# A change to a kernel

A Trainium2 kernel in raw Bass. Each change is traced through the code before it is run; then its result is given, and at the end why.

## The inputs

From the reference program:

~~~python
D_MODEL = 1024
BATCH = 1
SEQ = 256
DEPTH = 1
ATT_Q_HEADS = 8
ATT_KV_HEADS = 2
ATT_HEAD_DIM = 64
WINDOW = 128
ATT_BLOCK = 128
GLA_HEADS = 4
GLA_DK = 64
GLA_DV = 128
GLA_GATE_RANK = 16
GLA_GATE_NORMALIZER = 16.0
GLA_CHUNK = 64
N_EXPERTS = 32
TOP_K = 4
D_EXPERT = 1024
SWIGLU_LIMIT = 7.0
SWIGLU_ALPHA = 1.702
MOE_BLOCK = 128
NORM_EPS = 1e-6
ATT_WIDTH = ATT_Q_HEADS * ATT_HEAD_DIM
ATT_KV_WIDTH = ATT_KV_HEADS * ATT_HEAD_DIM
GLA_K_WIDTH = GLA_HEADS * GLA_DK
GLA_V_WIDTH = GLA_HEADS * GLA_DV
MIX_WIDTH = ATT_WIDTH + GLA_V_WIDTH
IN_SPLITS = (ATT_WIDTH, ATT_KV_WIDTH, ATT_KV_WIDTH, GLA_K_WIDTH, GLA_K_WIDTH, GLA_V_WIDTH, GLA_V_WIDTH, GLA_GATE_RANK)
IN_WIDTH = 2 * ATT_WIDTH + 2 * ATT_KV_WIDTH + 2 * GLA_K_WIDTH + 2 * GLA_V_WIDTH + GLA_GATE_RANK - ATT_WIDTH
HEAD_DIM = 64
NSA_HEADS = 4
NSA_W = NSA_HEADS * HEAD_DIM
NSA_CMP_LEN = 32
NSA_CMP_STRIDE = 16
NSA_CMP_HIDDEN = 256
NSA_SEL_BLOCK = 64
NSA_TOPN = 16
NSA_WINDOW = 512
MOBA_HEADS = 4
BIG = 1e9
def setup_inputs(seed=0):
    out = dict(first_inputs(seed))
    for name, value in second_inputs(seed + 1).items():
        if name != "x":
            out[name + "_2"] = value
    for name, value in third_inputs(seed + 2).items():
        if name != "x":
            out[name + "_3"] = value
    return out
def setup_inputs(seed=0):
    import zlib
    import numpy as np
    out = dict(_drawn_inputs(seed))
    spreads = {}
    factors = {'g_post_mix': 2.821,
     'g_post_ffn': 5.619,
     'sinks': 3.042,
     'b_mlp1': 4.62,
     'b_mlp2': 5.574,
     'c_3': 8.0,
     'w_ada_3': 8.0,
     'b_ada_3': 8.0,
     'norm1_3': 8.0,
     'norm2_3': 8.0,
     'w_in_3': 8.0,
     'w_ret_o_3': 8.0,
     'q_norm_3': 8.0,
     'kv_norm_3': 8.0,
     'w_uq_3': 8.0,
     'w_ukv_3': 8.0,
     'w_mla_o_3': 8.0,
     'w_out_3': 8.0,
     'w_grp_3': 8.0,
     'b_grp_3': 64.0,
     'w_exp_3': 8.0,
     'b_exp_3': 64.0,
     'w1_3': 8.0,
     'w3_3': 8.0,
     'w2_3': 8.0,
     'final_norm_3': 7.933}
    for name, (base, spread) in spreads.items():
        noise = np.random.default_rng([zlib.crc32(name.encode()), seed]).standard_normal(out[name].shape)
        drawn = base * np.exp(spread * noise) if base else spread * noise
        out[name] = __import__('jax').numpy.asarray(drawn.astype(out[name].dtype))
    for name, factor in factors.items():
        out[name] = (out[name] * factor).astype(out[name].dtype)
    return out
~~~

## The kernel

This version passes the check below. Parts that the changes do not touch are left out, as marked.

~~~python
from contextlib import ExitStack
import numpy as np
import concourse.bass as bass
from concourse import mybir
F32 = mybir.dt.float32
ALU = mybir.AluOpType
ACT = mybir.ActivationFunctionType
AX = mybir.AxisListType
P = 128
S = 256
NT = S // P
D = 1024
KT = D // P
# ... lines 14 to 22 left out
BANK = 512
# ... lines 24 to 26 left out
C1 = 32
STRIPS1 = 4
PASSES = E1 + TOP1 * S // C1
# ... lines 30 to 84 left out
    same = np.arange(P)[:, None] // BLK == np.arange(P // BLK)[None, :]
# ... lines 86 to 107 left out
    at, out = [0] * SLOTS, []
# ... lines 109 to 113 left out
def build(nc, I, out, rel_scratch):
    first, end, first_slab, release = product_plan()
    landed = landed_plan()
    with ExitStack() as ctx:
# ... lines 118 to 124 left out
        HTY = sb("HTY", [P, SLAB])
        HT = HTY[:, 0:KT * S].rearrange("p (k s) -> p k s", k=KT)
        Y = HTY[:, KT * S:].rearrange("p (a d) -> p a d", a=NT)
# ... lines 128 to 139 left out
        diag, same = sb("diag", [P, P]), sb("same", [P, P // BLK])
# ... lines 141 to 151 left out
        ps = ctx.enter_context(nc.psum_tensor("ps", [P, 8, BANK], F32))
# ... lines 153 to 158 left out
        def carve(base, *shape):
            n = int(np.prod(shape))
            assert base + n <= 13312, (base, shape)
            return shaped(scr[:, base:base + n], shape)
        b_router, b_route3 = rows[:, 0:32], rows[:, 32:68]
        qn_row, kvn_row = rows[:, 128:512], rows[:, 512:768]
        gla_norm, sinks = rows[:, 768:896], rows[:, 896:904]
        conv_g, conv_b, hgrn_g = rows[:, 1024:1280], rows[:, 1280:1536], rows[:, 1536:1792]
        iota = rows[:, 1792:1792 + NIOTA]
        cvec = shaped(cols[:, 0:16], (2, KT))
        b_gate = cols[:, 16:18]
        conv_bias = cols[:, 18:20]
        tab = cols[0:33, 24:32]
        cmp_pe = shaped(cols[:, 32:64], (2, 16))
        csil = shaped(cols[:, 64:80], (2, KT))
        var, std, rstd = stat[:, 64:80], stat[:, 80:96], stat[:, 96:112]
        moment = stat[:, 0:64]
        bnst = stat[:, 128:140]
        att_stat = [{n: stat[:, 144 + 32 * b + 4 * i:148 + 32 * b + 4 * i]
                     for i, n in enumerate(("max", "shift", "sum", "inv", "sink"))} for b in range(2)]
        relv = Y[0:8, 1, 0:BANK]
        onehot = Y[0:33, 1, BANK:2 * BANK]
        slab_landed = [sem(f"slab_landed{i}") for i in range(SLOTS)]
        product_ready, product_free = sem("product_ready"), sem("product_free")
        consts_landed, first_landed = sem("consts_landed"), sem("first_landed")
        vec_landed = [sem(f"vec_landed{i}") for i in range(GVSLOTS)]
        vec_used = sem("vec_used")
        zeros_ready = sem("zeros_ready")
        rel_stored, rel_landed = sem("rel_stored"), sem("rel_landed")
        moe1_params_landed = sem("moe1_params_landed")
        block2_params_landed, tables_landed = sem("block2_params"), sem("tables")
        x_landed, stored = sem("x_landed"), sem("stored")
        dve_step, act_step = sem("dve_step"), sem("act_step")
        var_ready, std_ready = sem("var_ready"), sem("std_ready")
        cond_ready, h1_ready, loglog_ready = (sem(n) for n in ("cond_ready", "h1_ready", "loglog_ready"))
        mix_ready, h2_ready, route_shift, route_exp, gates_ready = (sem(n) for n in (
            "mix_ready", "h2_ready", "route_shift", "route_exp", "gates_ready"))
        m1 = {n: sem("m1_" + n) for n in (
            "counted", "listed", "masked", "pick", "pick_back", "gather", "slots_read", "turn_tokens", "gather_read", "back", "back_read",
            "up", "up_read", "glu", "sig", "hidden", "turn", "turn_read", "gates_turned", "gates_read", "down_begun", "down", "down_read",
            "scatter", "sum", "sum_read", "step")}
        m1_slab_used = [sem(f"m1_slab_used{j}") for j in range(3)]
        m1_landed = [sem(f"m1_landed{i}") for i in range(6)]
        m1_row_landed = sem("m1_row_landed")
        m3 = {n: sem("m3_" + n) for n in (
            "counted", "listed", "masked", "pick", "pick_back", "gather", "gather_read", "up", "sil", "hidden", "turn",
            "turn_read", "down", "down_read", "back", "back_read", "sum", "sum_read", "step")}
        m3_landed = [sem(f"m3_landed{i}") for i in range(6)]
        x1_ready, blocks_ready, conv_gated, conv_ready, convln_ready, keep_ready, log_ready = (sem(n) for n in (
            "x1_ready", "blocks_ready", "conv_gated", "conv_ready", "convln_ready", "keep_ready", "log_ready"))
        y2_ready, relu_ready, x2_ready, u1_ready, cq_ready, rope_ready = (sem(n) for n in (
            "y2_ready", "relu_ready", "x2_ready", "u1_ready", "cq_ready", "rope_ready"))
        ret_scores, ret_decayed, ret_out, ret_copied, ret_ready, mlarope_ready = (sem(n) for n in (
            "ret_scores", "ret_decayed", "ret_out", "ret_copied", "ret_ready", "mlarope_ready"))
        ret_gated, merge_ready, u2_ready, final_ready, mla_ready, convsilu_ready = (sem(n) for n in (
            "ret_gated", "merge_ready", "u2_ready", "final_ready", "mla_ready", "convsilu_ready"))
        att = {n: sem("att_" + n) for n in (
            "scores", "scores_read", "shift", "probs", "turned", "turned_copied", "out", "out_read", "sink")}
        lin = {n: sem("lin_" + n) for n in (
            "cum", "qdiff", "qexp", "queries", "kexp", "keys", "keys_used", "ddiff", "dexp", "sub", "diag", "diag_used", "tiles",
            "merged", "out", "read")}
        sS, sP, sPT = carve(6400, 4, S), carve(7424, 4, S), carve(8448, 2, 4, P)
        BIASR, BIASCR, flip = carve(6400, 8, S), carve(8448, NT, 4, NCMP), carve(8704, P)
        ada_bias = [scr[0:6 * D // P, col:col + P] for col in (6144, 5120)]
        ada_quarters = carve(6272, P), carve(5248, P)
        Q1, AV = carve(0, 4, S), carve(1024, NT, P)
        GQ, GK = carve(1280, 2, S), carve(1792, 2, S)
        GVV, GG = carve(2304, NT, BANK), carve(3328, NT, BANK)
        GA, GZ, GL, CUM = carve(4352, S), carve(4608, 2, S), carve(5120, 2, S), carve(5632, 2, S)
        b1row = scr[:, 0:BANK]
# ... lines 229 to 235 stand in the diff
        rcur, gcur = carve(5760, NT), carve(5762, NT)
        EPASS, ESTEPS, EMORE = carve(5764, E1), carve(5796, S // C1), carve(3392, E1, S // C1)
        OFFSET1, START1, PASSED1 = carve(3648, PASSES + 2), carve(3714, PASSES + 2), carve(7084, PASSES + 2, E1)
        WORK = carve(3780, END1)
        gatesT = scr[0:E1, 5804:6060]
        b2row = scr[0:E1, 6060:7084]
        m1_slabs = [shaped(ring[:, j, :], (2, 2 * F1)) for j in range(3)] + [
            MOD[:, 1:5, :].rearrange("p (k m) d -> p k (m d)", k=2), shaped(HTY[:, :], (4, D)), carve(9216, 4, D)]
        GLA_KD = carve(10496, 2, 2, S)
        LQ = carve(6400, 2, NBLK, BLK)
        GLA_AT = carve(12032, 4, S), carve(4608, 4, P)
        GLA_LD, HG_LD = carve(10496, 2, PART, S), carve(5376, 2, PART, S)
        flat_h = H.rearrange("p a d -> p (a d)")
        QS, LQS = shaped(flat_h[:, 0:768], (2, 3, 2, NBLK * PART)), shaped(flat_h[:, 768:1152], (2, 3, NBLK, PART))
        OFFS = shaped(flat_h[:, 1152:1280], (4, P // BLK, PART))
        KS = shaped(HTY[:, 0:1536], (3, 2, S))
        Q2, QM = carve(0, 2, S), carve(512, 2, S)
        VS, VW, VM = carve(1024, NT, 64), carve(1152, NT, 64), carve(1280, NT, S)
        GN = carve(1792, NT, 12)
        KCT, BLOCKS, CHID = carve(1824, 2, S), carve(2336, 2, 16, NCMP), carve(2816, 2, 2, NCMP)
        VC = carve(2880, 64)
        CMID = carve(12032, 2, P)
        cmp_b1 = [scr[32 * (kv + 1):32 * (kv + 1) + 1, 13056:13312] for kv in range(2)]
        cw2, pww = carve(12288, 2, 2, 64), carve(12544, 2, S)
        convrow = scr[0:CONVW, 13056:13312]
        convw = carve(2944, 2, 32)
        CA, CG, CACC = carve(3520, 2, CONVW - 1 + S), carve(4096, 2, S), carve(4608, 2, S)
        CTOK, CSIL = carve(3520, NT, S), carve(4608, 2, S)
        QH, FH, IH, GH = carve(9472, 2, S), carve(9984, 2, S), carve(10496, NT, S), carve(11008, NT, S)
        HCUM, HLOG = carve(11520, 2, S), carve(4096, 2, S)
        ONSA = carve(12032, 4, 64)
        HG_KD, LQ2 = carve(0, 2, 2, S), carve(1024, 2, NBLK, BLK)
        HG_AT = carve(1824, 4, S), carve(3520, 4, P)
        FFT = carve(0, 32, S)
        RQ, RK = carve(0, 8, S), carve(2048, 8, S)
        RV, RG = carve(4096, NT, D), carve(6144, NT, D)
        RTMP = carve(8192, 2, 4, S)
        RT = carve(8192, 4, 2, S)
        CQ, CKV, KPE = carve(10240, NT, 384), carve(11008, NT, S), carve(11520, 2, S)
        CQT, CKVT = carve(12032, 3, S), carve(12800, 2, S)
        MG1, MG2 = carve(0, NT, D), MOD[:, 0:2, :]
        QNT, QPE, KNT, VV = carve(0, 8, S), carve(2048, 2, 4, S), carve(4096, 8, S), carve(9472, NT, D)
        YM = carve(0, NT, D)
        LR, LE = carve(0, NT, 36), carve(72, NT, 36)
        GE, MASK3 = carve(144, NT, E3), carve(208, NT, E3)
        LOGITS3, CHOSEN3 = carve(272, NT, 49), carve(370, NT, 49)
        INGROUP, BEST3 = carve(468, NT, 38), carve(544, NT, 38)
        TOPG, TOPE = carve(620, NT, 8), carve(636, NT, 8)
        GSEL, GPEN = carve(652, NT, G3), carve(660, NT, G3)
        MASKED3 = carve(668, 3 * E3)
        EPLACE3 = carve(764, NT, E3)
        QCOUNT, QSTEPS, QMORE = carve(828, QUADS), carve(836, S // C3), carve(844, QUADS, S // C3)
        PASSED, START3 = carve(908, PASSES3 + 2, QUADS), carve(1116, PASSES3 + 2)
        OFFSET3, WORK3 = carve(1142, PASSES3 + 2), carve(1168, WORK_COLUMNS - COUNT3)
        rcur3, gcur3 = carve(1203, NT, JOBS), carve(1211, NT, JOBS)
        PICK3, PICKG3 = carve(1280, NT, SLOTS3), carve(1536, NT, SLOTS3)
        PT3 = carve(1792, S)
        XG3, hT3 = carve(5120, KT, SLOTS3), carve(6144, 2, SLOTS3)
        sil3, aS3 = carve(6400, F3), carve(6656, F3)
        YS3 = carve(6912, D)
        m3_slabs = [shaped(v.rearrange("p k n -> p (k n)"), (2, KT, F3)) for v in m1_slabs[0:4]] + [
            shaped(v.rearrange("p k n -> p (k n)"), (4, D)) for v in m1_slabs[4:]]
        units = []
        def unit(kind, tile, group, nk, width):
            units.append((kind, tile, group, nk, width))
        for t in range(NT):
            for grp in range(2):
                unit("window", t, grp, P * (t + 1), 64)
        for t in range(NT):
# ... lines 305 to 344 left out
        def _(sp):
# ... lines 346 to 371 left out
            def expert_slab(e, j):
                sp.dma_start(m1_slabs[j], I["w_mlp1"][0][e][2 * P * j:2 * P * (j + 1), :].rearrange("(p k) n -> p k n", p=P)).then_inc(m1_landed[j], 16)
# ... lines 374 to 407 left out
            for half in range(2):
                load(s, slot(s, KT, 64, 2560)[:, :, 32 * half:32 * half + 32],
                     kpn(w3[:, 4736 + 32 * (1 - half):4768 + 32 * (1 - half)]))
            column_slabs(w3, [4800, 5312, 5824, 6336, 6848])
            column_slabs(I["w_ret_o_3"][0], [0, 512, 1024])
            for grp in range(2):
# ... lines 414 to 416 left out
                for half in range(2):
                    dst = shaped(ring[:, s % SLOTS, 2304:3072], (3, 4, 64))[:, :, :, 32 * half:32 * half + 32]
                    c = P + 32 * (1 - half)
# ... lines 420 to 458 left out
        def _(pool):
# ... lines 460 to 516 left out
            def expert_slab(e, j):
                pool.dma_start(m1_slabs[j].rearrange("p (t k) n -> p t k n", t=2),
# ... lines 519 to 523 left out
            pool.dma_start(b2row, I["b_mlp2"][0]).then_inc(moe1_params_landed, 16)
# ... lines 525 to 550 left out
        def _(pe):
# ... lines 552 to 565 left out
            def turn(src, ready=None):
                for a in range(NT):
                    if ready is not None:
                        pe.wait_ge(ready, a + 1)
                    for half in range(2):
                        b = bank()
                        for k in range(4):
                            mm = pe.transpose(b[:, P * k:P * (k + 1)], src[:, a, P * (4 * half + k):P * (4 * half + k + 1)],
# ... lines 574 to 585 left out
            def features(cols_of, rhs=HT, nk=KT, m=P):
                b = bank()
                for i, c in enumerate(cols_of):
                    if isinstance(c, tuple):
                        for k in range(nk):
                            for half in range(2):
                                mm = pe.matmul(b[64 * half:64 * half + 64, S * i:S * (i + 1)], c[half](k), rhs[:, k, :],
# ... lines 593 to 719 left out
                    for h in range(4):
                        for kt in range(a + 1):
                            w = AT[0][:, h, P * a:P * (a + 1)] if kt == 0 else AT[1][:, h, :]
                            mm = pe.matmul(ps[:, 4 + a, h * dv:(h + 1) * dv], w, v[:, kt, h * dv:(h + 1) * dv],
                                           start=kt == 0, stop=kt == a)
                mm.then_inc(lin["out"], 1)
            pe.wait_ge(first_landed, 16 * n_first)
            pe.wait_ge(cond_ready, 1)
            for i in range(4):
                modulation("ada1a", 0, i)
            pe.wait_ge(consts_landed, 16 * n_consts)
            pe.wait_ge(zeros_ready, 5)
            b = bank()
            close(pe.matmul(b[0:8, :], tab, onehot, start=True, stop=True))
            turn(H, h1_ready)
            pe.wait_ge(product_free, end["h1T"])
            s = first_slab["in1"]
            weights(s)
            w = slot(s, KT, BANK)
            features([col(w, 0), col(w, P)])
            features([col(w, 2 * P), col(w, 3 * P)])
            weights(s + 1)
            w = slot(s + 1, KT, BANK)
            features([twice(w, 0), twice(w, 64)])
            tokens(lambda k: w[:, k, P:2 * P], P)
            features([col(w, S), col(w, S + P)])
            weights(s + 2)
            w2 = slot(s + 2, KT, BANK)
            features([col(w2, 0), col(w2, P)])
            tokens(lambda k: w2[:, k, S:2 * S], S)
            weights(s + 3)
            w3 = slot(s + 3, KT, BANK)
            tokens(lambda k: w3[:, k, 0:S], S)
            tokens(lambda k: w3[:, k, S:2 * S], S)
            weights(s + 4)
            w4 = slot(s + 4, KT, 272)
            tokens(lambda k: w4[:, k, 0:S], S)
            features([col(w4, S, 16)], m=16)
            b = bank()
            pe.wait_ge(product_free, end["in1"])
            for c in range(2):
                mm = pe.matmul(b[:, S * c:S * (c + 1)], wgu[:, P * c:P * (c + 1)], GA[0:16, :], start=True, stop=True)
            close(mm)
            pe.wait_ge(rel_landed, 16 * (1 + 4 * NT))
            for i in range(4):
                b = bank()
                close(pe.matmul(b, flip, BIASR[:, 2 * i:2 * i + 2, :], start=True, stop=True))
            b = bank()
            close(pe.matmul(b[:, 0:NT * 4 * NCMP], flip, BIASCR, start=True, stop=True))
            def rest_of_modulation(i):
                for x in range(2):
                    modulation("ada1b", 0, 4 + 2 * i + x)
            attention(0, n_window, rest_of_modulation)
            linear_attention(0, GLA_KD, GLA_LD, GLA_AT, GVV, P)
            pe.wait_ge(mix_ready, 1)
            turn(Y)
            pe.wait_ge(product_free, end["mix1T"])
            wide_by_tile("out1")
            turn(H, h2_ready)
            pe.wait_ge(product_free, end["h2T"])
            tokens(lambda k: wr1[:, k, :], E1)
            pe.wait_ge(m1["masked"], 1)
            b = bank()
            for a in range(NT):
                pe.matmul(b[:, E1 * a:E1 * (a + 1)], tri[:, :], MASK[:, a, :], start=True, stop=a == 0)
                if a == 1:
                    pe.matmul(b[:, E1:2 * E1], ones[:, 0:P], MASK[:, 0, :], start=False, stop=True)
            for a in range(NT):
                mm = pe.matmul(b[:, 2 * E1:3 * E1], ones[:, 0:P], MASK[:, a, :], start=a == 0, stop=a == 1)
            close(mm)
            def sum_bank(a, half):
                return ps[:, 4 + 2 * a + half, :]
            def start_sums():
                pe.wait_ge(gates_ready, 1)
                for a in range(NT):
                    mm = pe.transpose(ps[0:E1, 7, P * a:P * (a + 1)], GT[:, a, :], ident[:, :])
                mm.then_inc(m1["gates_turned"], 1)
                pe.wait_ge(m1["gates_read"], 1)
                pe.wait_ge(moe1_params_landed, 16)
                for a in range(NT):
                    for half in range(2):
                        pe.matmul(sum_bank(a, half), gatesT[:, P * a:P * (a + 1)], b2row[:, BANK * half:BANK * (half + 1)],
                                  start=True, stop=False, skip_group_check=True)
            def gather(n):
                pe.wait_ge(m1["pick"], n + 1)
                if not (isinstance(n, int) and n == 0):
                    pe.wait_ge(m1["gather_read"], n)
                for a in range(NT):
                    for q in range(STRIPS1):
                        mm = pe.matmul(ps[C1 * q:C1 * (q + 1), 3, 0:S], PICK[:, a, :], H[:, a, S * q:S * (q + 1)],
                                       start=a == 0, stop=a == NT - 1)
                mm.then_inc(m1["gather"], 1)
            def turn_tokens(n):
                pe.wait_ge(m1["slots_read"], n + 1)
                for i in range(2):
                    mm = pe.transpose(ps[:, 3, P * i:P * (i + 1)], XS[:, i:S:2], ident[:, :])
                mm.then_inc(m1["turn_tokens"], 1)
            def back(n):
                pe.wait_ge(m1["pick_back"], n + 1)
                for a in range(NT):
                    mm = pe.transpose(ps[:, 2, S + P * a:S + P * (a + 1)], PICKG[:, a, :, :].rearrange("p t c -> p (t c)"),
                                      ident[:, :])
                mm.then_inc(m1["back"], 1)
            def up(n, b, e):
                if b == 0 and not (isinstance(n, int) and n == 0):
                    pe.wait_ge(m1["up_read"], n)
                for j in (2 * b, 2 * b + 1):
                    if j == 3:
                        pe.wait_ge(m1_row_landed, 16 * e + 16)
                    pe.wait_ge(m1_landed[j], 16 * e + 16)
                    for i in range(2):
                        for c in range(STRIPS1):
                            mm = pe.matmul(ps[C1 * c:C1 * (c + 1), 0, :], XG[:, 2 * j + i, :],
                                           m1_slabs[j][:, i, BANK * c:BANK * (c + 1)], start=j + i == 0, stop=False)
                    if j < 3:
                        mm.then_inc(m1_slab_used[j], 1)
                if b == 1:
                    for c in range(STRIPS1):
                        mm = pe.matmul(ps[C1 * c:C1 * (c + 1), 0, :], ones[32 * c:32 * c + 1, 0:C1], b1row[32 * c:32 * c + 1, :],
                                       start=False, stop=True)
                    mm.then_inc(m1["up"], 1)
            def turn_hidden(n):
                pe.wait_ge(m1["hidden"], n + 1)
                pe.wait_ge(m1["back_read"], n + 1)
                for i in range(2):
                    mm = pe.transpose(ps[:, 2, P * i:P * (i + 1)], aS[:, i:S:2], ident[:, :])
                mm.then_inc(m1["turn"], 1)
            def down(n, e):
# ... lines 848 to 869 stand in the diff
            def expert_pass(n, e, e_before):
                pe.wait_ge(m1["gather_read"], n + 1)
                up(n, 0, e)
                turn_hidden(n - 1)
                gather(n + 1)
                down(n - 1, e_before)
                turn_tokens(n + 1)
                up(n, 1, e)
                scatter(n - 1)
                back(n)
            pe.sem_inc(m1["scatter"], 1)
            pe.wait_ge(product_free, end["rank1"])
            gather(0)
            turn_tokens(0)
            pe.wait_ge(m1["gather_read"], 1)
            up(0, 0, 0)
            up(0, 1, 0)
            start_sums()
            gather(1)
            turn_tokens(1)
            back(0)
            pe.wait_ge(m1["listed"], 1)
            n_passes = pe.value_load(work[0:1, 0:1], min_val=E1, max_val=PASSES)
            with pe.Fori(1, n_passes) as n:
                expert_pass(n, expert_of(n), expert_of(n - 1))
            turn_hidden(n_passes - 1)
            down(n_passes - 1, expert_of(n_passes - 1))
            scatter(n_passes - 1, last=True)
            pe.wait_ge(x1_ready, 1)
            pe.wait_ge(block2_params_landed, 96)
            turn(X)
            b = bank()
            for c in range(2):
                mm = pe.transpose(b[:, 32 * c:32 * c + CONVW], convrow[:, P * c:P * (c + 1)], ident[0:CONVW, 0:CONVW])
            close(mm)
            pe.wait_ge(product_free, end["x1T"])
            s = first_slab["in2"]
            weights(s)
            w = slot(s, KT, BANK)
            features([col(w, 0), col(w, P)])
            features([twice(w, 256), twice(w, 320)])
            features([twice(w, 384)])
            tokens(lambda k: w[:, k, 448:512], 64)
            weights(s + 1)
            w1 = slot(s + 1, KT, 396)
            features([twice(w1, 0)])
            tokens(lambda k: w1[:, k, 64:140], 76)
            features([col(w1, 140), col(w1, 268)])
            for i in range(4):
                weights(s + 2 + i)
                wi = slot(s + 2 + i, KT, BANK)
                if i < 3:
                    features([col(wi, 0), col(wi, P)])
                if i in (1, 2):
                    features([col(wi, S), col(wi, S + P)])
                if i == 3:
                    tokens(lambda k: wi[:, k, 0:S], S)
                if i in (0, 3):
                    tokens(lambda k: wi[:, k, S:2 * S], S)
            pe.wait_ge(blocks_ready, 1)
            for kv in range(2):
                s = first_slab["cmp2"] + kv
                weights(s)
                w = slot(s, 16, S)
                b = bank()
                for k in range(16):
                    for c in range(2):
                        pe.matmul(b[64 * c:64 * c + NCMP, 0:P], BLOCKS[:, kv, k, :], w[:, k, P * c:P * (c + 1)], start=k == 0, stop=False)
                r = 32 * (kv + 1)
# ... lines 939 to 949 left out
            for half in range(2):
                mm = mm_k(b[64 * half:64 * half + 64, 0:NCMP], lambda k: cw2[:, 0, k, :], lambda k: CHID[:, 0, k, :], 2)
# ... lines 952 to 974 left out
            turn(Y)
# ... lines 976 to 1030 left out
            turn(Y)
# ... lines 1032 to 1059 left out
            for half in range(2):
                tokens(lambda k: w[:, k, 4 * half:4 * half + 4, P:], BANK, lhs=CKVT, nk=2)
# ... lines 1062 to 1065 left out
            turn(Y)
# ... lines 1067 to 1075 left out
            for a in range(NT):
                for half in range(2):
                    pe.matmul(sum_bank(a, half), ones[0:1, 0:P], BD[0:1, 0:2, 1, :], start=True, stop=False, skip_group_check=True)
# ... lines 1079 to 1087 left out
            def gather(n):
                pe.wait_ge(m3["pick"], n + 1)
                if not (isinstance(n, int) and n <= 1):
                    pe.wait_ge(m3["down_read"], n - 1)
                for half in range(2):
                    for k in range(4):
                        mm = mm_k(ps[:, 2 + half, P * k:P * (k + 1)], lambda a: H[:, a, 4 * half + k:D:KT],
# ... lines 1095 to 1105 left out
            def scatter(n, last=False):
                pe.wait_ge(m3["back_read"], n + 1)
                pe.wait_ge(m3["down_read"], n + 1)
                for a in range(NT):
                    for half in range(2):
                        mm = pe.matmul(sum_bank(a, half), PT3[:, P * a:P * (a + 1)], YS3[:, BANK * half:BANK * (half + 1)],
                                       start=False, stop=last, skip_group_check=True)
                if last:
# ... lines 1114 to 1125 left out
            def down(n, q):
# ... lines 1127 to 1129 left out
                for half in range(2):
                    for c in range(2):
                        for t in range(JOBS):
                            mm = pe.matmul(ps[32 * t:32 * (t + 1), 2 + half, :], hT3[:, c, C3 * t:C3 * (t + 1)],
                                           m3_slabs[4 + t // 2][:, 2 * (t % 2) + c, BANK * half:BANK * (half + 1)],
# ... lines 1135 to 1150 left out
            scatter(n_passes - 1, last=True)
        @block.scalar
        def _(act):
# ... lines 1154 to 1165 left out
            def read(dst, src, func=ACT.Copy, **kw):
# ... lines 1167 to 1173 left out
            def turned():
                for a in range(NT):
                    for half in range(2):
                        b = product()
                        read(HT[:, 4 * half:4 * half + 4, P * a:P * (a + 1)], b.rearrange("p (k n) -> p k n", k=4))
            def wide(dst, func=ACT.Copy):
# ... lines 1180 to 1190 left out
            def diagonal(b, first_slot, n):
                v = b[:, 0:S * n].rearrange("p (c n) -> p c n", c=n)
                act.activation(BD[0:64, first_slot:first_slot + n, 0, :], v[0:64], ACT.Copy)
# ... lines 1194 to 1197 left out
            def attention(u0, u1, between=lambda i: None):
                for u in range(u0, u1):
# ... lines 1200 to 1216 left out
                    act.activation(sPT[0:n, 0:kts, :, :].rearrange("p k h q -> p k (h q)"), ps[0:n, 6:6 + kts, :], ACT.Copy)\
# ... lines 1218 to 1228 left out
            def linear_attention(n, cum, KDb, dst, dv):
# ... lines 1230 to 1238 left out
                for a in range(NT):
                    act.activation(dst[:, a, :], ps[:, 4 + a, 0:4 * dv], ACT.Copy).then_inc(lin["read"], 1)
            def log_sigmoid_part(dst, src):
                step(act.activation(dst, src, ACT.Abs))
                step(act.activation(dst, dst, ACT.Exp, scale=-1.0))
                act.activation(dst, dst, ACT.Ln, bias=1.0).then_inc(loglog_ready, 1)
            act.wait_ge(first_landed, 16 * n_first)
            act.activation(csil[:, :, :], cvec[:, :, :], ACT.Silu).then_inc(cond_ready, 1)
            root(2)
            for i in range(4):
                modulation(0, i)
            act.wait_ge(consts_landed, 16 * n_consts)
            b = product()
            read(relv, b[0:8, :])
            act.wait_ge(product_free, end["rel"])
            act.dma_start(rel_scratch, relv).then_inc(rel_stored, 16)
            turned()
            for i in range(2):
                b = product()
                read(Q1[:, 2 * i:2 * i + 2, :], two(b))
            diagonal(product(), 0, 2)
            read(AV[:, :, :], two(product(), P))
            read(GQ[:, :, :], two(product()), scale=0.125)
            read(GK[:, :, :], two(product()))
            for i in range(2):
                read(GVV[:, :, S * i:S * (i + 1)], two(product()))
            for i in range(2):
                read(GG[:, :, S * i:S * (i + 1)], two(product()), ACT.Silu)
            read(GA[0:16, :], product()[0:16, 0:S])
            b = product()
            act.activation(GZ[:, 0, :], b[:, 0:S], ACT.Identity, bias=b_gate[:, 0:1])
            read(GZ[:, 1, :], b[:, S:2 * S], ACT.Identity, bias=b_gate[:, 1:2])
            act.wait_ge(product_free, end["gate1"])
            log_sigmoid_part(GL[:, :, :], GZ[:, :, :])
            for i in range(4):
                read(BIAS[:, 2 * i:2 * i + 2, :], two(product()))
            read(BIASC[:, :, :, :].rearrange("p t h n -> p (t h n)"), product()[:, 0:NT * 4 * NCMP])
            def rest_of_modulation(i):
                modulation(0, 4 + 2 * i)
                modulation(0, 5 + 2 * i)
                if i == 1:
                    within_blocks(0, GLA_LD)
            attention(0, n_window, rest_of_modulation)
            queries_decay(0, LQ[:, :, :, :])
            linear_attention(0, CUM, GLA_KD, Y[:, :, BANK:], P)
            root(8)
            turned()
            wide_by_tile(H, 2)
            turned()
            read(LOGITS1[:, :, 4:], two(product(), E1))
            act.wait_ge(route_shift, 1)
            act.activation(LX[:, :, :], LX[:, :, :], ACT.Exp).then_inc(route_exp, 1)
            read(MASKED[:, :], product()[:, 0:3 * E1])
            def slots(n):
                act.wait_ge(m1["gather"], n + 1)
                act.activation(XS, ps[:, 3, 0:S], ACT.Copy).then_inc(m1["slots_read"], 1)
            def gathered(n):
                if not (isinstance(n, int) and n == 0):
                    act.wait_ge(m1["up"], n)
                act.wait_ge(m1["turn_tokens"], n + 1)
                act.activation(XG.rearrange("p (q i) c -> p i q c", i=2), ps[:, 3, 0:S].rearrange("p (i q c) -> p i q c", i=2, q=STRIPS1),
                               ACT.Copy).then_inc(m1["gather_read"], 1)
            def way_back(n):
                act.wait_ge(m1["back"], n + 1)
                act.activation(GPT, ps[:, 2, S:2 * S], ACT.Copy).then_inc(m1["back_read"], 1)
            def gate(n):
                act.wait_ge(m1["glu"], n + 1)
                act.activation(sig, glu, ACT.Sigmoid, scale=1.702).then_inc(m1["sig"], 1)
            def turned_hidden(n):
                act.wait_ge(m1["turn"], n + 1)
                act.activation(aT, two(ps[:, 2, :], P), ACT.Copy).then_inc(m1["turn_read"], 1)
# ... lines 1310 to 1316 stand in the diff
                outputs(n - 1)
                gathered(n + 1)
                gate(n)
                way_back(n)
            slots(0)
            gathered(0)
            gate(0)
            act.wait_ge(m1["gates_turned"], 1)
            act.activation(gatesT, ps[0:E1, 7, 0:S], ACT.Copy).then_inc(m1["gates_read"], 1)
            slots(1)
            gathered(1)
            way_back(0)
            act.wait_ge(m1["listed"], 1)
            n_passes = act.value_load(work[0:1, 0:1], min_val=E1, max_val=PASSES)
            with act.Fori(1, n_passes) as n:
                expert_pass(n)
            turned_hidden(n_passes - 1)
            outputs(n_passes - 1)
            act.wait_ge(m1["sum"], 1)
            for a in range(NT):
                act.activation(Y[:, a, :].rearrange("p (c n) -> p c n", c=2), ps[:, 4 + 2 * a:6 + 2 * a, :], ACT.Copy)\
                    .then_inc(m1["sum_read"], 1)
            root(2)
            turned()
            read(convw[:, :, 0:CONVW], two(product(), 32)[:, :, 0:CONVW])
            read(Q2[:, :, :], two(product()))
            read(KCT[:, :, :], two(product()))
            diagonal(product(), 0, 1)
            read(VS[:, :, :], two(product(), 64))
            diagonal(product(), 1, 1)
            b = two(product(), 76)
            act.activation(GN[:, :, :], b[:, :, 64:76], ACT.Sigmoid)
            read(VW[:, :, :], b[:, :, 0:64])
            read(QM[:, :, :], two(product()))
            diagonal(product(), 2, 2)
            read(VM[:, :, :], two(product()))
            read(CA[:, :, CONVW - 1:], two(product()))
            read(CG[:, :, :], two(product()), ACT.Sigmoid)
            read(QH[:, :, :], two(product()))
            read(FH[:, :, :], two(product()))
            read(IH[:, :, :], two(product()))
            read(GH[:, :, :], two(product()), ACT.Sigmoid)
            act.wait_ge(conv_gated, 1)
            act.wait_ge(product_free, end["in2"])
            log_sigmoid_part(HLOG[:, :, :], FH[:, :, :])
            act.wait_ge(log_ready, 1)
            act.activation(FH[:, :, :], FH[:, :, :], ACT.Sigmoid, scale=-1.0).then_inc(keep_ready, 1)
            for kv in range(2):
                b = product()
                act.activation(CMID[0:NCMP, kv, :], b[0:NCMP, 0:P], ACT.Gelu_apprx_tanh)
                read(CMID[64:64 + NCMP, kv, :], b[64:64 + NCMP, 0:P], ACT.Gelu_apprx_tanh)
            read(CHID[:, :, :, :], product()[:, 0:2 * P].rearrange("p (a c n) -> p a c n", a=2, c=2)[:, :, :, 0:NCMP])
            b = product()
            act.activation(KC[0:64, 0, :], b[0:64, 0:NCMP], ACT.Copy)
            read(KC[64:P, 1, :], b[64:P, 0:NCMP])
            read(VC[0:NCMP, :], product()[0:NCMP, 0:64])
            attention(n_window, n_window + n_nsa, lambda i: modulation(1, i))
            for i in range(n_nsa, 12):
                modulation(1, i)
                if i == 10:
                    within_blocks(1, HG_LD)
                    queries_decay(1, LQ2[:, :, :, :])
            read(CTOK[:, :, :], two(product()))
            root(2)
            act.wait_ge(convln_ready, 1)
            act.activation(CTOK[:, :, :], CTOK[:, :, :], ACT.Silu).then_inc(convsilu_ready, 1)
            read(CSIL[:, :, :], two(product()))
            read(Y[:, :, 512:768], two(product()))
            linear_attention(1, HCUM, HG_KD, Y[:, :, 768:], 64)
            root(8)
            turned()
            wide_by_tile(H, 1)
            turned()
            for i in range(16):
                read(FFT[:, 2 * i:2 * i + 2, :], two(product()), ACT.Relu)
            for i in range(8):
                read(H[:, :, P * i:P * (i + 1)], two(product(), P))
            for a in range(NT):
                root(1)
                root(1)
            turned()
            for i in range(4):
                read(RQ[:, 2 * i:2 * i + 2, :], two(product()))
            for i in range(4):
                read(RK[:, 2 * i:2 * i + 2, :], two(product()))
            wide(RV)
            wide(RG, ACT.Silu)
            for a in range(NT):
                read(CQ[:, a, :], product()[:, 0:384])
            read(CKV[:, :, :], two(product()))
            read(KPE[:, :, :], two(product()))
            root(4)
            for h in range(4):
                act.wait_ge(ret_out, h + 1)
                act.activation(Y[:, :, S * h:S * (h + 1)], two(ps[:, 6 + h % 2, :]), ACT.Copy).then_inc(ret_copied, 1)
# ... lines 1412 to 1438 left out
            def gathered(n):
                for half in range(2):
                    act.wait_ge(m3["gather"], 2 * n + half + 1)
                    act.activation(XG3[:, 4 * half:4 * half + 4, :], ps[:, 2 + half, :].rearrange("p (k c) -> p k c", k=4),
                                   ACT.Copy).then_inc(m3["gather_read"], 1)
# ... lines 1444 to 1446 left out
            def turned_hidden(n):
                act.wait_ge(m3["turn"], n + 1)
                act.activation(hT3[:, :, :], two(ps[:, 1, :], P), ACT.Copy).then_inc(m3["turn_read"], 1)
            def way_back(n):
                act.wait_ge(m3["back"], n + 1)
                act.activation(PT3, ps[:, 1, S:2 * S], ACT.Copy).then_inc(m3["back_read"], 1)
            def outputs(n):
                act.wait_ge(m3["down"], n + 1)
                act.activation(YS3.rearrange("p (c n) -> p c n", c=2), ps[:, 2:4, :], ACT.Copy).then_inc(m3["down_read"], 1)
# ... lines 1456 to 1468 left out
            for a in range(NT):
                act.activation(Y[:, a, :].rearrange("p (c n) -> p c n", c=2), ps[:, 4 + 2 * a:6 + 2 * a, :], ACT.Copy)\
# ... lines 1471 to 1473 left out
        def _(dve):
# ... lines 1475 to 1580 left out
            def finish(u):
# ... lines 1582 to 1595 left out
                dst = Y[:, t, at:at + 4 * width].rearrange("p (h d) -> p h d", h=4)
# ... lines 1597 to 1608 left out
            def within_blocks(n, q, k, cum, LDb):
# ... lines 1610 to 1633 left out
                def weigh_parts_before():
                    step(dve.memset(QS, 0.0))
                    dve.wait_ge(lin["dexp"], n + 1)
                    for h in range(2):
                        for pair in range(2):
                            rows_ = slice(64 * h, 64 * h + 64)
# ... lines 1640 to 1660 left out
            def linear_attention(n, q, k, LQb, KDb, AT):
# ... lines 1662 to 1667 left out
                for h in range(2):
                    for pair in range(2):
                        rows_ = slice(64 * h, 64 * h + 64)
# ... lines 1671 to 1727 left out
            o = Y[:, :, BANK:]
# ... lines 1729 to 1749 left out
            def picked(n):
                shape = [P, NT, C1]
                tell(dve.tensor_tensor(PICK[:, :, :], both(iota[:, 0:C1]), rcur.unsqueeze(2).to_broadcast(shape), ALU.is_equal),
# ... lines 1753 to 1757 left out
            def pick_back(n):
                shape = [P, NT, STRIPS1, C1]
# ... lines 1760 to 1770 left out
            shape = [P, E1, S // C1]
            step(dve.tensor_scalar(ESTEPS, iota[:, 0:S // C1], float(C1), None, ALU.mult))
# ... lines 1773 to 1792 left out
            def activation(n, astep):
                dve.wait_ge(m1["up"], n + 1)
                tell(dve.tensor_scalar(glu, ps[:, 0, 0:BANK:2], 7.0, None, ALU.min), m1["glu"], n + 1)
                tell(dve.tensor_scalar(lin1, ps[:, 0, 1:BANK:2], 7.0, -7.0, ALU.min, ALU.max), m1["up_read"], n + 1)
                dve.wait_ge(m1["sig"], n + 1)
                astep(dve.tensor_tensor(sig, sig, glu, ALU.mult))
                tell(dve.scalar_tensor_tensor(aS, lin1, 1.0, sig, ALU.add, ALU.mult), m1["hidden"], n + 1)
# ... lines 1800 to 1802 left out
            step(dve.tensor_scalar(OFFSET1, OFFSET1, float(C1), None, ALU.mult))
# ... lines 1804 to 1824 left out
            add_gated_norm(Y, 5, m1["sum_read"], NT)
# ... lines 1826 to 1829 left out
            for kv in range(2):
                for r in range(2):
                    for jh in range(2):
                        hs = slice(64 * r, 64 * r + 64)
# ... lines 1834 to 1873 left out
            o = Y[:, :, 768:]
# ... lines 1875 to 1903 left out
            for h in range(2):
                hs = slice(64 * h, 64 * h + 64)
# ... lines 1906 to 1922 left out
            for a in range(NT):
                for h in range(4):
                    moments(Y[:, a, S * h:S * (h + 1)], 4 * a + h)
            inverse_roots(8, 1e-6)
            for a in range(NT):
                for h in range(4):
                    yh = Y[:, a, S * h:S * (h + 1)]
                    center_scale(yh, yh, 4 * a + h)
            tell(dve.tensor_tensor(Y[:, :, :], Y[:, :, :], RG[:, :, :], ALU.mult), ret_ready, 1)
# ... lines 1932 to 2047 left out
            add_gated(Y, 5)
# ... lines 2049 to 2073 left out
~~~

## The check

Each version is built for the chip and then run in the instruction-level simulator with its race detector on. The run must end, and the outputs must be finite and agree with the reference within bounds. A version can fail by a data race, a semaphore race, a deadlock, NaN or inf, wrong values, a read of memory that it has not written, or a refusal by the build. The simulator fills memory that was never written with NaN and refuses most reads of bytes that still belong to an earlier tile.

## Change 1, to the kernel above

~~~diff
--- before.py
+++ after.py
@@ -229,7 +229,7 @@
         XG, XS, GPT = carve(512, KT, C1), carve(768, S), carve(1024, S)
         PICK, PICKG = carve(1280, NT, C1), carve(1344, NT, STRIPS1, C1)
         glu, lin1, sig, aS = carve(1600, S), carve(1856, S), carve(2112, S), carve(2368, S)
-        aT, YS = carve(2624, 2, P), carve(2880, BANK)
+        aT, YS = carve(2624, 2, P), carve(2880, S)
         GT, EPLACE, MASK = carve(5248, NT, E1), carve(5312, NT, E1), carve(5376, NT, E1)
         MASKED, LX = carve(5440, 3 * E1), carve(5536, NT, E1)
         LOGITS1, CHOSEN1, TOPL = carve(5600, NT, 4 + E1), carve(5672, NT, 4 + E1), carve(5744, NT, 8)
@@ -848,22 +848,21 @@
                 pe.wait_ge(m1["turn_read"], n + 1)
                 for j in (4, 5):
                     pe.wait_ge(m1_landed[j], 16 * e + 16)
-                    for i in range(2):
-                        for t in range(2):
-                            c = 2 * (j - 4) + t
-                            for half in range(2):
-                                r = 2 * C1 * half + C1 * t
-                                mm = pe.matmul(ps[r:r + C1, 1, :], aT[:, i, C1 * c:C1 * (c + 1)],
-                                               m1_slabs[j][:, 2 * t + i, BANK * half:BANK * (half + 1)],
-                                               start=j + i == 4, stop=j + i == 6)
+                    for t in range(2):
+                        c = 2 * (j - 4) + t
+                        for i in range(2):
+                            for q in range(STRIPS1):
+                                mm = pe.matmul(ps[C1 * q:C1 * (q + 1), 1, 0:S], aT[:, i, C1 * c:C1 * (c + 1)],
+                                               m1_slabs[j][:, 2 * t + i, S * q:S * (q + 1)],
+                                               start=c + i == 0, stop=c + i == 4)
                     mm.then_inc(m1["down_begun" if j == 4 else "down"], 1)
             def scatter(n, last=False):
                 pe.wait_ge(m1["down_read"], n + 1)
                 for a in range(NT):
-                    for half in range(2):
-                        r = slice(2 * C1 * half, 2 * C1 * (half + 1))
-                        mm = pe.matmul(sum_bank(a, half), GPT[r, P * a:P * (a + 1)], YS[r, :], start=False, stop=last,
-                                       skip_group_check=True)
+                    for q in range(STRIPS1):
+                        r = slice(C1 * q, C1 * (q + 1))
+                        mm = pe.matmul(sum_bank(a, q // 2)[:, S * (q % 2):S * (q % 2 + 1)], GPT[r, P * a:P * (a + 1)], YS[r, :],
+                                       start=False, stop=last, skip_group_check=True)
                 mm.then_inc(m1["sum" if last else "scatter"], 1)
             def expert_of(n):
                 return pe.value_load(work[0:1, bass.ds(n + OF_PASS, 1)], min_val=0, max_val=E1 - 1)
@@ -1310,7 +1309,7 @@
             def outputs(n):
                 act.wait_ge(m1["scatter"], n + 1)
                 act.wait_ge(m1["down"], n + 1)
-                act.activation(YS, ps[:, 1, :], ACT.Copy).then_inc(m1["down_read"], 1)
+                act.activation(YS, ps[:, 1, 0:S], ACT.Copy).then_inc(m1["down_read"], 1)
             def expert_pass(n):
                 turned_hidden(n - 1)
                 slots(n + 1)
~~~

### Trace

1. Hunks in order.
 - `YS` shrinks from `carve(2880, BANK)` to `carve(2880, S)`: scratch columns 2880..3135 in place of 2880..3391.
 - `down`: bank 1 goes from (half, t) strips of 512 columns to four strips q of 256 columns. Loops are reordered to t, i, q, and the start and stop tests change. Increments of `down_begun` and `down` stay.
 - `scatter`: 64-row operands per half become 32-row operands per q. Destinations become half banks of banks 4..7.
 - `outputs`: the ScalarE copy of bank 1 reads columns 0:S.

2. `YS` space. The tile stays inside its former range, so it overlaps no new neighbour; `EMORE` at 3392 is further away. The copy moves `ps[:, 1, 0:S]`, [128, 256], into `YS`, [128, 256]. Shapes agree, and both are legal for ScalarE reading PSUM and writing SBUF.

3. `down`, accumulation flags. For j=4, t=0 gives c=0: at i=0, c+i=0, so all four q start; at i=1, c+i=1, so they add. t=1 gives c=1, with sums 1 and 2. For j=5, c=2 gives 2 and 3, and c=3 gives 3 and 4. Thus `start` is true once per strip and `stop` only at c=3, i=1. Could one strip's start clear another's bits? Strip q writes partitions 32q..32q+31 of bank 1, one quadrant each. The Trainium skill's PSUM page limits a clear to the bank times the quadrants written. The four starts do not touch each other.

4. `down`, values. `aT[:, i, C1*c:C1*(c+1)]` is [128, 32], and `m1_slabs[j][:, 2*t+i, S*q:S*(q+1)]` is [128, 256] out of D=1024, with q=3 ending at 1024. The pairing of c, i and slab row 2t+i matches the removed code. Formerly strip (half, t) held only c of parity t, and `scatter` summed two strips through 64 rows of GPT. Now each strip holds the complete sum over eight products for one quarter of the output columns. Bank 1 columns 256..511 are no longer read.

5. `down`, waits. `pe.wait_ge(m1["turn_read"], n + 1)` and `pe.wait_ge(m1_landed[j], 16 * e + 16)` remain. The last `mm` for j=4 is t=1, i=1, q=3, after every use of slab 4; the increment is attached to that matmul, and matmuls finish in program order. The same holds for j=5. The slab release counts are unchanged.

6. Handshake of `YS` and bank 1 at n=0, a middle n and the last. `pe.sem_inc(m1["scatter"], 1)` lets `outputs(0)` pass at 1. Scatter(0) raises it to 2, which `outputs(1)` needs. `scatter(n)` waits for `down_read` ≥ n+1. Within `expert_pass(n)`, `down(n-1)` precedes `scatter(n-1)`, so the next `down` on PE follows a wait on the read of bank 1. The last scatter increments `sum`. One increment per call is kept, so no deadlock appears.

7. `scatter`, values. GPT is the transpose of PICKG viewed as `(t c)` with t over STRIPS1=4, so row block 32q is strip q of the pick. The old sum used strips 0 and 1 for one half and 2 and 3 for the other, so each had to carry the same gates. q=0 goes to columns 0:256 of `sum_bank(a,0)`, q=1 to 256:512 there, and q=2 and q=3 to `sum_bank(a,1)`. These are output columns 256q..256q+255, as in step 4. The lines filling PICKG are left out.

8. `scatter`, accumulation bits. `start_sums` writes all 512 columns of each sum bank with `start=True`, setting bits on every column. The new 256-column writes use `start=False` and add. Nothing reopens a group.

9. `scatter`, placement in the PE array. `lhsT` is `GPT[r, ...]` with r = 0:32, 32:64, 64:96, 96:128, and `rhs` is `YS[r, :]` on the same rows. Start partitions 0/32/64/96 are legal. Each q occupies its own row group of the array, with 128 output columns, so it writes all four quadrants. For a=0:
 - q=0: row tile 0, bank 4, columns 0..255.
 - q=1: row tile 32, bank 4, columns 256..511.
 - q=2: row tile 64, bank 5, columns 0..255.
 - q=3: row tile 96, bank 5, columns 256..511.
For a=1 the same pairs hit banks 6 and 7. Question: are q=0 and q=1 kept apart? They are adjacent on the PE with no wait between. The skill's TensorE page says matmuls in distinct row groups run concurrently, starting about 4 ns apart; in-order completion therefore does not separate their writes. The PSUM page says different row tiles cannot access one bank at the same time and that software must synchronise them, with `PSUM_COLLISION` measured for one bank × quadrant at 4 or more columns. Disjoint columns do not help, and 256 columns is far above 4.

10. Comparison with the removed lines. There, half 0 used rows 0..63 into bank 4 or 6, and half 1 used rows 64..127 into bank 5 or 7: adjacent matmuls on different row tiles had different banks. In `up`, the bias matmuls with `ones[32 * c:32 * c + 1, 0:C1]` also use four row tiles, but each writes only quadrant c of bank 0. The new scatter is unlike both, since two row tiles share a bank and every quadrant.

11. Weighing. Values, counts, shapes and space close. What does not close is the pair q=0/q=1 (and q=2/q=3) in `scatter`: unordered writes from different row tiles into one PSUM bank, on every pass. The remaining doubt is whether the check models concurrency inside the PE; if PE matmuls count as fully ordered, the version would give the right sums. The forecast is a PSUM bank conflict at the first `scatter`, held with moderate confidence.

Verdict before the run: it fails with a data race (chance of passing: 45 in 100).

### Result

The version failed with a data race.

~~~text
PsumBankConflict: PSUM bank conflict (core 0): PE WRITE(ps) and the earlier PE WRITE(ps) both use PSUM bank 4, partitions 0-31, and nothing orders them: the earlier instruction is PE instruction #1062 and engine PE is only synchronized with PE instructions through #1039. PSUM collision: two Tensor Engine matmuls from different row tiles (stationary operands at SBUF partitions 0 and 32, tiling mode 32x128) write the same PSUM bank quadrant (partitions 0-127 and 0-127) without ordering. The PE array runs different row tiles of one tiling mode concurrently; on trn2 this is NRT error 1004 (PSUM_COLLISION) at 4 or more fp32 columns per matmul and silently wrong sums at 1-2 columns.
Prior Instruction I-1781 :  PE Matmult wait:S[m1_down_read]>=R[PE_PE___fori_1638_i_snap_1641] out=[dt.float32@ps_set+2048:[[4096, 128], [1, 256]]] in=[dt.float32@scr_set+2880:[[13312, 32], [1, 256]], dt.float32@scr_set+1024:[[13312, 32], [1, 128]]] start_tensor_calc=False stop_tensor_calc=False tile_size=(32, 128) tile_position=(0, 0) 
Current Instruction I-1782 :  PE Matmult out=[dt.float32@ps_set+2304:[[4096, 128], [1, 256]]] in=[dt.float32@scr_set+428864:[[13312, 32], [1, 256]], dt.float32@scr_set+427008:[[13312, 32], [1, 128]]] start_tensor_calc=False stop_tensor_calc=False tile_size=(32, 128) tile_position=(32, 0) 
~~~

## Trying a fix

Step 9 found it: PE I-1781 (`scatter` q=0, row tile 0) and I-1782 (q=1, row tile 32) write bank 4, partitions 0-127, unordered. Each row tile needs its own bank: bank 4+q holds quarter q for both `a`, so seeding and final copy must follow.

~~~diff
--- before.py
+++ after.py
@@ -798,7 +798,7 @@
                 pe.wait_ge(moe1_params_landed, 16)
                 for a in range(NT):
-                    for half in range(2):
-                        pe.matmul(sum_bank(a, half), gatesT[:, P * a:P * (a + 1)], b2row[:, BANK * half:BANK * (half + 1)],
-                                  start=True, stop=False, skip_group_check=True)
+                    for q in range(STRIPS1):
+                        pe.matmul(ps[:, 4 + q, S * a:S * (a + 1)], gatesT[:, P * a:P * (a + 1)], b2row[:, S * q:S * (q + 1)],
+                                  start=a == 0, stop=False, skip_group_check=True)
             def gather(n):
                 pe.wait_ge(m1["pick"], n + 1)
@@ -862,5 +862,5 @@
                     for q in range(STRIPS1):
                         r = slice(C1 * q, C1 * (q + 1))
-                        mm = pe.matmul(sum_bank(a, q // 2)[:, S * (q % 2):S * (q % 2 + 1)], GPT[r, P * a:P * (a + 1)], YS[r, :],
+                        mm = pe.matmul(ps[:, 4 + q, S * a:S * (a + 1)], GPT[r, P * a:P * (a + 1)], YS[r, :],
                                        start=False, stop=last, skip_group_check=True)
                 mm.then_inc(m1["sum" if last else "scatter"], 1)
@@ -1334,5 +1334,5 @@
             act.wait_ge(m1["sum"], 1)
             for a in range(NT):
-                act.activation(Y[:, a, :].rearrange("p (c n) -> p c n", c=2), ps[:, 4 + 2 * a:6 + 2 * a, :], ACT.Copy)\
+                act.activation(Y[:, a, :].rearrange("p (c n) -> p c n", c=4), ps[:, 4:8, S * a:S * (a + 1)], ACT.Copy)\
                     .then_inc(m1["sum_read"], 1)
             root(2)
~~~

Each scatter row tile q now writes only bank 4+q. The seeds come from row tile 0, but the `down_read` wait orders them before every scatter. The new risk is two column halves sharing a bank: only a=0 may start, and a=1 overwrites where that start left the bits clear. The copy reassembles four quarters per `a`, with unchanged counts. The group flags are the remaining doubt; a pass is likely. Chance of passing: 87 in 100.

The patched version passed the check.

The patched version passed, in simulation and not on a chip, so private banks for the row tiles are borne out; the three hunks were not tested apart. The patch cures the fault without a new wait and keeps the four 256-column strips. "Each row tile needs its own bank" is too strong: the message objects to writes "without ordering", so a semaphore wait between them would also answer it.

## Why change 1 failed

The rule comes from the Trainium skill's PSUM page: matmuls from different row tiles may not write one PSUM bank × quadrant at the same time, and software must order them. Before the change, `sum_bank(a, half)` gave rows 0..63 and rows 64..127 different banks.

A chip would be harmed too: the message gives error 1004 on trn2 at four or more fp32 columns per matmul, and each of these matmuls writes 256. This kernel on a chip: not run.

The trace in hindsight. The forecast was right, and for the right cause. Step 9 decided it, and step 10's contrast holds. The result settles step 11's doubt: the check does model concurrent row tiles inside the PE. Step 7 left the filling of PICKG open; the patched version keeps the same strips and row blocks and passes, which supports its gates in simulation. No second fault showed.

To carry over. When a matmul's contraction is split into strips that fall on different row tiles, list each strip's row tile beside its PSUM bank and quadrants. Matmuls from different row tiles of one tiling mode, adjacent or not, that no semaphore wait or explicit drain orders need different banks or disjoint quadrants; disjoint columns of one bank are not enough.
